# A change to a kernel

A Trainium2 kernel in raw Bass. Each change is traced through the code before it is run; then its result is given, and at the end why.

## The inputs

From the reference program:

~~~python
D_MODEL = 1024
BATCH = 1
SEQ = 256
DEPTH = 2
PLE_DIM = 256
ROPE_THETA = 10000.0
EPS = 1e-6
NEG_INF = -1e30
HEAD_DIM = 64
A_HEADS = 8
A_KV_GROUPS = 2
A_CMP_LEN = 32
A_CMP_STRIDE = 16
A_CMP_HIDDEN = 256
A_SEL_LEN = 64
A_TOPK = 16
A_WINDOW = 512
A_Q_CHUNK = 128
A_FORCE_BONUS = 1e4
B_HEADS = 8
B_KV_HEADS = 2
B_WINDOW = 128
B_BLOCK = 128
C_HEADS = 8
C_Q_RANK = 256
C_KV_RANK = 256
C_NOPE = 64
C_ROPE = 32
C_V = 64
C_Q_BLOCK = 128
D_FF = int(math.ceil(8 * D_MODEL / 3 / 256)) * 256
A_Q = A_HEADS * HEAD_DIM
A_KV = A_KV_GROUPS * HEAD_DIM
A_GATES = A_HEADS * 3
B_Q = B_HEADS * HEAD_DIM
B_KV = B_KV_HEADS * HEAD_DIM
IN_SIZES = (A_Q, A_KV, A_KV, A_KV, A_KV, A_KV, A_KV, A_GATES, B_Q, B_KV, B_KV, C_Q_RANK, C_KV_RANK, C_ROPE)
IN_COLS = sum(IN_SIZES)
A_OUT = A_HEADS * HEAD_DIM
B_OUT = B_HEADS * HEAD_DIM
C_OUT = C_HEADS * C_V
MEM_LEN = 256
CONV_WIDTH = 4
SSD_D_INNER = D_MODEL
SSD_HEAD_DIM = 64
SSD_HEADS = SSD_D_INNER // SSD_HEAD_DIM
SSD_GROUPS = 2
def setup_inputs(seed=0):
    out = dict(first_inputs(seed))
    for name, value in second_inputs(seed + 1).items():
        if name != "x":
            out[name + "_2"] = value
    return out
def setup_inputs(seed=0):
    import zlib
    import numpy as np
    out = dict(_drawn_inputs(seed))
    spreads = {}
    factors = {'a_cmp_pos_k': 5.27,
     'b_sinks': 5.005,
     'c_q_norm': 5.286,
     'c_kv_norm': 3.265,
     'ple_norm': 3.438,
     'norm_xattn_2': 8.0,
     'norm_mem_2': 8.0,
     'norm_ffn_2': 7.651,
     'norm_final_2': 8.698,
     'ssd_conv_b_2': 3.256,
     'ssd_norm_2': 4.419,
     'ml_conv_b_2': 4.407,
     'ml_i_bias_2': 64.0,
     'ml_norm_2': 7.428,
     'hgrn_lb_logits_2': 8.0,
     'hgrn_norm_2': 6.205}
    for name, (base, spread) in spreads.items():
        noise = np.random.default_rng([zlib.crc32(name.encode()), seed]).standard_normal(out[name].shape)
        drawn = base * np.exp(spread * noise) if base else spread * noise
        out[name] = __import__('jax').numpy.asarray(drawn.astype(out[name].dtype))
    for name, factor in factors.items():
        out[name] = (out[name] * factor).astype(out[name].dtype)
    return out
~~~

## The kernel

This version passes the check below. Parts that the changes do not touch are left out, as marked.

~~~python
from contextlib import ExitStack, contextmanager
import numpy as np
import concourse.bass as bass
from concourse import mybir
F32 = mybir.dt.float32
F32R = mybir.dt.float32r
I32 = mybir.dt.int32
U32 = mybir.dt.uint32
ALU = mybir.AluOpType
ACT = mybir.ActivationFunctionType
AX = mybir.AxisListType.X
P = 128
D = 1024
KT = D // P
T = 256
MT = T // P
# ... lines 17 to 19 left out
HD = 64
BLK = 512
CHUNK_BLOCKS = 4
CHUNK = BLK * CHUNK_BLOCKS
ARENA = 28600
SLOTS = 8
N_CMP = (T - 32) // 16 + 1
D_FF = 2816
FF_T = D_FF // P
# ... lines 29 to 35 left out
GROUPS = MT * SLOTS_PER_TOKEN // PER_GROUP
# ... lines 37 to 40 left out
    at, out = 0, {}
# ... lines 42 to 63 left out
CHUNKS_1 = sum(chunks_of(k, n) for _, k, n in STREAM_1)
# ... lines 65 to 67 left out
def bc(ap, shape):
    return ap.to_broadcast(list(shape))
class Chain:
    def __init__(self, eng, sem):
        self.eng, self.sem, self.n = eng, sem, 0
# ... lines 73 to 81 left out
    def __init__(self, k, n, chunk0, group0):
        self.k, self.n, self.chunk0, self.group0 = k, n, chunk0, group0
# ... lines 84 to 87 left out
    def __init__(self, k, ph, start, without=0):
        self.k, self.ph = k, ph
        self.first, self.last = ph.first_chunk, k.next_chunk - without
        self.done = {"high": self.first, "low": self.first}
        self.high, self.end = k.at_parts(start, self.HIGH_SLOTS, CHUNK)
# ... lines 93 to 103 left out
        whole = k.ring[:, v % SLOTS, :]
        dve.tensor_tensor(k.ring_low[v % SLOTS], whole, self.high[:, c % self.HIGH_SLOTS, :].bitcast(F32), ALU.subtract
                          ).then_inc(self.ph.sem("chunk_split"), 1)
    def first_high(self, act, count):
        for v in range(self.done["high"], self.first + count):
            self.chunk_high(act, v)
        self.done["high"] = max(self.done["high"], self.first + count)
    def first_low(self, dve, count):
        for v in range(self.done["low"], self.first + count):
            self.chunk_low(dve, v)
        self.done["low"] = max(self.done["low"], self.first + count)
    def high_for(self, act, lin, n, ahead=2):
        for v in self.upto("high", lin, n, ahead):
            self.chunk_high(act, v)
    def low_for(self, dve, lin, n, ahead=2):
        for v in self.upto("low", lin, n, ahead):
            self.chunk_low(dve, v)
    def upto(self, part, lin, n, ahead):
        end = min(lin.chunk0 + -(-(n + 1) * lin.k // CHUNK_BLOCKS) + ahead, self.last)
        begin, self.done[part] = self.done[part], max(end, self.done[part])
        return range(begin, end)
    def parts(self, v, block):
        cols = slice(block % CHUNK_BLOCKS * BLK, (block % CHUNK_BLOCKS + 1) * BLK)
        return (self.high[:, (v - self.first) % self.HIGH_SLOTS, cols], self.k.ring_low[v % SLOTS][:, cols])
class Operand:
    def __init__(self, ph, name, whole, high, low):
        self.whole, self.parts = whole, (high, low)
        self.high_ready, self.split_ready = ph.sem(name + "_high"), ph.sem(name + "_split")
    def make_high(self, act):
        act.activation(self.parts[0], self.whole, ACT.Copy).then_inc(self.high_ready, 1)
    def make_low(self, dve):
        dve.wait_ge(self.high_ready, 1)
        dve.tensor_tensor(self.parts[1], self.whole, self.parts[0].bitcast(F32), ALU.subtract).then_inc(self.split_ready, 1)
    def wait(self, pe):
        pe.wait_ge(self.split_ready, 1)
        return self.parts
class Phase:
    def __init__(self, kern, name, stack):
        self.kern, self.name, self.stack, self.sems = kern, name, stack, {}
        self.first_chunk, self.groups = kern.next_chunk, 0
    def sem(self, what):
        if what not in self.sems:
            self.sems[what] = self.kern.nc.alloc_semaphore(name=f"{self.name}_{what}_{self.kern.n_phases}")
        return self.sems[what]
    def linear(self, name, grouped=True):
# ... lines 149 to 151 left out
        lin = Linear(kt, n, k.next_chunk, self.groups)
# ... lines 153 to 157 left out
class Kernel:
    def __init__(self, nc, dram, stack):
        self.nc, self.dram, self.stack = nc, dram, stack
        self.n_phases = self.n_parts = 0
        self.stream, self.stream_at, self.next_chunk = STREAM_1, 0, 0
        self.layer = None
        self.cleared = []
        def sb(name, shape, dt=F32):
            return stack.enter_context(nc.sbuf_tensor(name, shape, dt))
# ... lines 167 to 172 left out
        self.par = sb("par", [P, PAR_W])
        self.gain_row = sb("gain_row", [P, D])
        self.ident = sb("ident", [P, P])
        self.ones = sb("ones", [P, P])
# ... lines 177 to 184 left out
        self.stat = sb("stat", [P, 8, 64])
# ... lines 186 to 189 left out
        self.hT_low = self.parts("hT_low", hT_offset, KT, T)[:]
        self.ps = stack.enter_context(nc.psum_tensor("ps", [P, 8, BLK], F32))
# ... lines 192 to 196 left out
    def at_parts(self, start, *shape):
        self.n_parts += 1
        end = start + int(np.prod(shape))
        assert end <= ARENA, (start, shape)
        return self.parts(f"parts{self.n_parts}", self.arena_offset + 4 * start, *shape)[:], end
# ... lines 202 to 210 left out
    def p1(self, name, n=None):
        a, w = P1[name]
        v = self.par[:, a:a + w]
        return v if n is None else v.rearrange("p (a b) -> p a b", a=n)
# ... lines 215 to 219 left out
    def phase(self, name):
        with ExitStack() as stack:
            ph = Phase(self, name, stack)
            yield ph
        self.n_phases += 1
    @contextmanager
    def engines(self, ph):
# ... lines 227 to 234 left out
    def uses_before(self, v):
        s = v % SLOTS
        if self.layer is not None:
            return self.layer * USES_1[s] + v // SLOTS
        return (DEPTH * USES_1[s] if self.stream is STREAM_2 else 0) + v // SLOTS
# ... lines 240 to 247 stand in the diff
                if a < CHUNKS_1:
                    source, uses = self.layer * CHUNKS_1 + a, self.uses_before(a)
                elif a >= VIRTUAL_1:
                    source, uses = (self.layer + 1) * CHUNKS_1 + (a - VIRTUAL_1), (self.layer + 1) * USES_1[s]
                else:
                    continue
            elif a < CHUNKS_2:
                source, uses = DEPTH * CHUNKS_1 + a, self.uses_before(a)
            else:
                continue
# ... lines 258 to 281 stand in the diff
            v = lin.chunk0 + block // CHUNK_BLOCKS
            if split:
                if block % CHUNK_BLOCKS == 0:
                    pe.wait_ge(ph.sem("chunk_split"), v - split.first + 1)
                high, low = split.parts(v, block)
# ... lines 287 to 306 left out
        last.then_inc(ph.sem("pair_done"), 1)
    def linear_piece(self, pe, ph, lin, xT, split, n, ks, fs, turned, done):
        g = lin.group0 + n
        pair = g % 2
        if g >= 2 and ks[0] == 0 and fs[0] == 0:
            pe.wait_ge(ph.sem(f"pair_free{pair}"), g // 2)
        frees = fs[-1] == 3
        for k in ks:
            if turned is not None:
                pe.wait_ge(turned.split_ready, k + 1)
            block = n * lin.k + k
            v = lin.chunk0 + block // CHUNK_BLOCKS
            pe.wait_ge(ph.sem("chunk_split"), v - split.first + 1)
            high, low = split.parts(v, block)
# ... lines 321 to 328 left out
            last.then_inc(ph.sem("pair_done" if done else "half_done"), 1)
    def take(self, eng, ph, lin, n, release=True):
        g = lin.group0 + n
        eng.wait_ge(ph.sem("pair_done"), g + 1)
        block = n * lin.k + lin.k - 1
        if release and lin.chunk_ends(block):
            eng.sem_inc(self.ring_free[(lin.chunk0 + block // CHUNK_BLOCKS) % SLOTS], 1)
        pair = g % 2
        return self.ps[:, 2 * pair:2 * pair + 2, :], ph.sem(f"pair_free{pair}")
    def keep_busy(self, pe, bank, count):
        for _ in range(count):
            pe.matmul(self.ps[:, bank, 0:2 * P], self.ident[:], self.causal[:], start=True, stop=True)
# ... lines 341 to 348 left out
    def turned(self, eng, ph, name, i, banks):
        eng.wait_ge(ph.sem(f"{name}_turned"), i + 1)
        return self.ps[:, banks[i % len(banks)], :]
    def root_table(self, act):
        act.activation(self.unit[:, 1:2], self.unit[:, 0:1], ACT.Sqrt)
    def rstd_vector_before(self, dve, ph, link, ss, ms, width, tag=""):
        ins = dve.tensor_scalar(ms, ss, 1.0 / width, EPS, ALU.mult, ALU.add)
        ins.then_inc(ph.sem("mean_ready" + tag), 1)
    def rstd_scalar(self, act, ph, link, ms, y, tag="", turn=1):
        act.wait_ge(ph.sem("mean_ready" + tag), turn)
        act.activation(y, ms, ACT.Sqrt).then_inc(ph.sem("rough_ready" + tag), 1)
    def rstd_vector_after(self, dve, ph, link, ms, y, t, tag="", turn=1):
# ... lines 361 to 366 left out
class Turned:
    def __init__(self, ph, sources, parts, diag=None, tag="mix_"):
        self.kern, self.sources, self.high, self.low, self.diag = ph.kern, sources, parts[0], parts[1], diag
        self.groups = len(sources) * KT // 2
        self.turned, self.high_ready, self.split_ready = (ph.sem(tag + what) for what in ("turned", "high_ready", "split_ready"))
        self.diag_ready = ph.sem(tag + "diag_ready") if diag is not None else None
    def bank(self, i):
        return self.kern.ps[:, 4 + i // 2 % 4, (i % 2) * T:(i % 2 + 1) * T]
    def turn(self, pe):
# ... lines 376 to 379 left out
        for j in range(self.groups):
            if j >= 4:
                pe.wait_ge(self.split_ready, 2 * (j - 4) + 2)
# ... lines 383 to 390 left out
            last.then_inc(self.turned, 1)
    def make_high(self, act):
        for i in range(2 * self.groups):
            act.wait_ge(self.turned, i // 2 + 1)
            gain = self.sources[i // KT][1]
            act.activation(self.high[:, i, :], self.bank(i), ACT.Copy, scale=gain[:, i % KT:i % KT + 1]).then_inc(self.high_ready, 1)
    def make_low(self, dve):
        for i in range(2 * self.groups):
            dve.wait_ge(self.high_ready, 2 * (i // 2) + 2)
            gain = self.sources[i // KT][1]
            dve.scalar_tensor_tensor(out=self.low[:, i, :], in0=self.bank(i), scalar=gain[:, i % KT:i % KT + 1],
                                     in1=self.high[:, i, :].bitcast(F32), op0=ALU.mult, op1=ALU.subtract).then_inc(self.split_ready, 1)
class Norm(Turned):
    def __init__(self, ph, x, gain, parts, diag, junk=None, tag="norm_", stat=0):
        super().__init__(ph, [(x, gain)], parts, diag[:, 0:MT * P].rearrange("p (m t) -> p m t", m=MT), tag)
        self.ph, self.x, self.tag = ph, x, tag
        flat = lambda a: self.kern.ps[:, a:a + 2, :].rearrange("p a b -> p (a b)")
        self.junk = junk or (flat(0), flat(2))
        self.ss, self.ms, self.y, self.t = (self.kern.stat[:, i, stat:stat + MT] for i in range(4))
        self.squares_summed = ph.sem(tag + "squares_summed")
    def squares(self, act):
        act.activation(self.junk[0], self.x[:, 0, :], ACT.Square, accum_out=self.ss[:, 0:1]).then_inc(self.squares_summed, 1)
        self.kern.rstd_scalar(act, self.ph, None, self.ms, self.y, self.tag)
    def statistics(self, dve, link):
        link(dve.tensor_tensor_reduce(self.junk[1], self.x[:, 1, :], self.x[:, 1, :], 1.0, 0.0, ALU.mult, ALU.add, self.ss[:, 1:2]))
        dve.wait_ge(self.squares_summed, 1)
        self.kern.rstd_vector_before(dve, self.ph, link, self.ss, self.ms, D, self.tag)
# ... lines 418 to 423 stand in the diff
        junk, _ = k.at(0, 2, D)
        with k.engines(ph) as block:
            @block.scalar
            def _(act):
                act.activation(junk[:, 0, :], k.x[:, 0, :], ACT.Square, accum_out=ss[:, 0:1]).then_inc(ph.sem("squares_summed"), 1)
                k.rstd_scalar(act, ph, None, ms, y)
            @block.vector
            def _(dve):
                link = Chain(dve, ph.sem("dve_chain"))
                link(dve.tensor_tensor_reduce(junk[:, 1, :], k.x[:, 1, :], k.x[:, 1, :], 1.0, 0.0, ALU.mult, ALU.add, ss[:, 1:2]))
                dve.wait_ge(ph.sem("squares_summed"), 1)
# ... lines 435 to 439 left out
def constants_phase(k):
    with k.phase("constants") as ph:
# ... lines 442 to 451 left out
        with k.engines(ph) as block:
            @block.sync
            def _(sp):
                sp.dma_start(posi, k.dram["positions"]).then_inc(ph.sem("positions_loaded"), 16)
                sp.dma_start(freq, k.dram["freq"]).then_inc(ph.sem("freq_loaded"), 16)
                sp.dma_start(k.x[:], k.dram["x"]).then_inc(ph.sem("x_loaded"), 16)
                sp.dma_start(k.par[:], k.dram["params"][0]).then_inc(ph.sem("par_loaded"), 16)
                for s in range(SLOTS):
                    sp.dma_start(k.ring[:, s, :], k.dram["stream"][s]).then_inc(k.ring_full[s], 16)
                sp.wait_ge(ph.sem("x_loaded"), 16)
                sp.wait_ge(ph.sem("par_loaded"), 16)
# ... lines 463 to 486 left out
                link = Chain(dve, ph.sem("dve_chain"))
# ... lines 488 to 506 left out
            def _(act):
                act.wait_ge(ph.sem("angles_ready"), 1)
                act.activation(k.rope[:, 0], red, ACT.Sin)
                act.activation(k.rope[:, 1], ang, ACT.Sin)
                act.wait_ge(ph.sem("unit_set"), 1)
                k.root_table(act)
def rotate(dve, link, x, out, cos, sin, t1, t2):
    _, mt, heads, width = x.shape
    half = width // 2
# ... lines 516 to 524 left out
class Tiles1:
    def __init__(self, k):
        a = 0
        self.gT, a = k.at(a, 24, T)
# ... lines 529 to 535 left out
        self.sgate, a = k.at(a, MT, 24)
        self.x_high, b = k.at_parts(a, KT, T)
        self.x_low, b = k.at_parts(b, KT, T)
        self.kcmpT, a = k.at(a, N_CMP)
        self.vcmp, a = k.at(a, 2, HD)
# ... lines 541 to 547 stand in the diff
        self.t1, a = k.at(a, MT, 8, 32)
        self.t2, a = k.at(a, MT, 8, 32)
        self.project_end = a
        self.qcT, a = k.at(shared, 8, T)
        self.kcT, a = k.at(a, 8, T)
# ... lines 553 to 568 left out
        self.merged_low, _ = k.at_parts(shared, KT, T)
        self.mergedT, a = k.at(shared, KT, T)
        self.tmp, a = k.at(a, 4, T)
        self.branch_end = a
        self.merged_high, _ = k.at_parts(0, KT, T)
        self.heads_high, b = k.at_parts(24 * T, 3, 4, T)
        assert b <= shared - 3 * 4 * T
def project_phase(k, z):
    with k.phase("project") as ph:
        lins = [ph.linear(n) for n in ("rot0", "rot1", "rot2", "values", "latents")]
        gates = ph.linear("gates")
# ... lines 580 to 582 left out
        parts = (z.x_high, z.x_low)
        split = Split(k, ph, z.project_end)
        norm = Norm(ph, k.x, k.p1("mix_norm"), parts, z.rot[:, 0].rearrange("p j h d -> p (j h d)"))
        with k.engines(ph) as block:
            @block.sync
            def _(sp):
                k.load_ahead(sp, ph)
                if k.layer == 0:
                    sp.dma_start(k.gain_row[:], k.dram["gain_rows"][0]).then_inc(ph.sem("gain_loaded"), 16)
                    sp.wait_ge(ph.sem("gain_loaded"), 16)
# ... lines 593 to 612 left out
            def _(dve):
                link = Chain(dve, ph.sem("dve_chain"))
# ... lines 615 to 636 left out
                for i in range(7):
                    bank = k.turned(dve, ph, "heads", i, [6, 7])
# ... lines 639 to 671 left out
        ss, ms, y, t = (k.stat[:, i, 0:4] for i in range(4))
# ... lines 673 to 679 left out
            def _(sp):
                k.load_ahead(sp, ph)
            @block.gpsimd
            def _(pool):
                pool.memset(z.win[0:HD, :, 2 * N_CMP:n4], 0.0).then_inc(ph.sem("windows_padded"), 1)
                pool.memset(z.win[HD:P, :, 0:2 * N_CMP], 0.0).then_inc(ph.sem("windows_padded"), 1)
# ... lines 686 to 692 left out
                act.sem_inc(ph.sem("squares_summed"), 1)
# ... lines 694 to 714 left out
                link = Chain(dve, ph.sem("dve_chain"))
# ... lines 716 to 724 left out
                dve.wait_ge(ph.sem("squares_summed"), 1)
# ... lines 726 to 741 left out
                dve.tensor_copy(z.hidT.rearrange("p j a n -> p (j a n)"), k.ps[:, 7, 0:2 * n4]).then_inc(ph.sem("hidden_ready"), 1)
# ... lines 743 to 789 left out
                pe.wait_ge(ph.sem("hidden_ready"), 1)
# ... lines 791 to 807 left out
    def __init__(self, q, key, value, n_keys, scale, out, mask=None, coef=None, sink=None, add=False,
                 contract=1, pieces=1, mixed=False):
        self.q, self.key, self.value, self.n_keys, self.scale, self.out = q, key, value, n_keys, scale, out
        self.mask, self.coef, self.sink, self.add = mask, coef, sink, add
# ... lines 812 to 818 left out
def attention_phase(k, name, batches, probs, probsT, sums, nmax, out_banks):
    nb = len(batches)
    with k.phase(name) as ph:
# ... lines 822 to 825 left out
        with k.engines(ph) as block:
# ... lines 827 to 869 left out
            def _(dve):
                link = Chain(dve, ph.sem("dve_chain"))
# ... lines 872 to 904 left out
                def scale(b):
# ... lines 906 to 936 left out
            def _(act):
                link = Chain(act, ph.sem("act_chain"))
# ... lines 939 to 948 left out
                def copy(b):
# ... lines 950 to 954 left out
                    tiles = len(bt.key_tiles)
                    act.activation(probsT[0:n, b % 2, 0:tiles].rearrange("p a h q -> p a (h q)"), k.ps[0:n, 4:4 + tiles, :],
                                   ACT.Copy).then_inc(ph.sem("probs_turned_copied"), 1)
                exps(0)
                exps(1)
                for b in range(nb):
# ... lines 961 to 1129 stand in the diff
                    dve.sem_inc(free, 1)
                    x_part = k.x[:, :, n * BLK:(n + 1) * BLK]
                    link(dve.tensor_tensor(x_part, x_part, part, ALU.add))
def first_layer(k):
    k.next_chunk, k.stream_at = 0, 0
# ... lines 1135 to 1138 left out
    gate = z.sgate.rearrange("p m (c h) -> p m c h", c=3)
    sinks = k.p1("sinks")
    group = lambda h: slice(HD * (h // 2), HD * (h // 2) + HD)
    for pair in range(2):
        for m in range(MT):
# ... lines 1144 to 1156 left out
            batches += [
                Batch(q_a, lambda h, c: z.kcmpT[group(h), :], lambda h, kt, j: z.vcmp[0:N_CMP, h // 2, :], N_CMP,
                      HD ** -0.5, outs[0], k.cmp_mask[:, m], both(gate[:, m, 0]), mixed=True),
                Batch(q_a, keys(0), vals(1), n_keys, HD ** -0.5, outs[0], causal, both(gate[:, m, 1]), add=True, mixed=True),
                Batch(q_a, keys(1), vals(2), n_keys, HD ** -0.5, outs[0], causal, both(gate[:, m, 2]), add=True, mixed=True),
                Batch(q_b, keys(2), vals(3), n_keys, HD ** -0.5, outs[1], band, sink=both(sinks), mixed=True),
                Batch(q_c, lambda h, c, n=n_keys, head=head: z.kcT[0:96, head(h), 0:n],
# ... lines 1164 to 1173 stand in the diff
        a = 0
        self.xcT, a = k.at(a, 20, T)
        self.xmT, a = k.at(a, KT, T + 3)
        self.z, a = k.at(a, MT, D)
        self.og, a = k.at(a, MT, D)
        self.small, a = k.at(a, MT, 24)
        h_high, _ = k.at_parts(a, KT, T)
        self.h_parts = (h_high, k.hT_low)
        self.yb, a = k.at(a, MT, D)
        self.ya, a = k.at(a, MT, D)
        self.shared = a
# ... lines 1185 to 1196 left out
        self.tmp, a = k.at(a, MT, 16)
        self.split = a
def even_mixer_phase(k, z):
    with k.phase("even_mixer") as ph:
# ... lines 1201 to 1216 left out
        ss, ms, y, t = (k.stat[:, i, 8:12] for i in range(4))
        parts = z.h_parts
        split = Split(k, ph, z.split)
        norm = Norm(ph, k.x, k.p2("norm_mix"), parts, z.og[:, 0, :])
        with k.engines(ph) as block:
            @block.sync
            def _(sp):
                k.load_ahead(sp, ph)
# ... lines 1225 to 1293 left out
            def _(pool):
                pool.memset(z.xbcT[:, :, 0:3], 0.0).then_inc(ph.sem("padded"), 1)
                pool.memset(z.xmT[:, :, 0:3], 0.0).then_inc(ph.sem("padded"), 1)
# ... lines 1297 to 1328 left out
                    act.sem_inc(ph.sem("squares_summed"), 1)
# ... lines 1330 to 1379 left out
                link = Chain(dve, ph.sem("dve_chain"))
# ... lines 1381 to 1475 left out
                dve.wait_ge(ph.sem("squares_summed"), 2)
# ... lines 1477 to 1480 left out
def mlstm_phase(k, z):
    with k.phase("mlstm") as ph:
        H, DH = 4, 256
# ... lines 1484 to 1496 left out
        tmp, mintra, bend, rmax, m_prev, wt, den, bmt = (st(8 + i) for i in range(8))
        tmp2 = tmp.rearrange("p (m h) -> p m h", m=MT)
        ss, ms, y, t = (st(16 + i) for i in range(4))
# ... lines 1500 to 1504 left out
            def _(sp):
                k.load_ahead(sp, ph)
# ... lines 1507 to 1541 left out
                act.sem_inc(ph.sem("squares_summed"), 1)
                k.rstd_scalar(act, ph, link, ms, y)
            @block.gpsimd
            def _(pool):
                pool.memset(v[:, :, :, DH:DH + 1], 1.0).then_inc(ph.sem("ones_column"), 1)
            @block.vector
            def _(dve):
                link = Chain(dve, ph.sem("dve_chain"))
# ... lines 1550 to 1619 left out
                dve.wait_ge(ph.sem("squares_summed"), 1)
# ... lines 1621 to 1704 left out
        lin = ph.linear(lin_name)
        mix_low, _ = k.at_parts(at, KT * len(sources), T)
        mix_high, a = k.at_parts(spare, KT * len(sources), T)
        split = Split(k, ph, a)
# ... lines 1709 to 1711 left out
            def _(sp):
                k.load_ahead(sp, ph)
            @block.tensor
            def _(pe):
                mix.turn(pe)
                k.linear_tok(pe, ph, lin, (mix_high, mix_low), split=split, turned=mix)
            @block.scalar
            def _(act):
                split.first_high(act, 1)
                mix.make_high(act)
                split.high_for(act, lin, 1)
                k.root_table(act)
            @block.vector
            def _(dve):
                split.first_low(dve, 1)
                mix.make_low(dve)
                add_to_x(k, dve, ph, lin, split)
# ... lines 1729 to 1732 left out
        self.h_parts = (h_high, k.hT_low)
        self.v, a = k.at(a, MT, D)
        self.gate, a = k.at(a, MT, D)
        self.kT, a = k.at(a, KT, T)
        self.qT, a = k.at(a, KT, T)
        self.kd, _ = k.at(a, MT, 8, P)
        self.fT, a = k.at(a, KT, T)
        self.state, _ = k.at(a, 3, 8, P)
# ... lines 1741 to 1750 left out
        self.split = a
# ... lines 1752 to 1756 left out
        parts = z.h_parts
        split = Split(k, ph, z.split)
        norm = Norm(ph, k.x, k.p2("norm_mix"), parts, z.gate[:, 0, :])
# ... lines 1760 to 1773 left out
            def _(sp):
                k.load_ahead(sp, ph)
# ... lines 1776 to 1820 left out
            def _(pool):
                link = Chain(pool, ph.sem("pool_chain"))
                link(pool.memset(z.reset, 1.0))
                link(pool.memset(z.reset.rearrange("p (c l) -> p c l", l=HD)[:, :, 0:1], 0.0))
                pool.sem_inc(ph.sem("reset_ready"), 1)
# ... lines 1826 to 2009 left out
            def _(sp):
                sp.dma_start(memory, k.dram["mem"]).then_inc(ph.sem("mem_loaded"), 16)
                k.load_ahead(sp, ph)
# ... lines 2013 to 2544 left out
                def _(sp):
                    sp.dma_start(dram["out"], k.x[:]).then_inc(ph.sem("stored"), 16)
                    sp.wait_ge(ph.sem("stored"), 16)
# ... lines 2548 to 2642 left out
~~~

## The check

Each version is built for the chip and then run in the instruction-level simulator with its race detector on. The run must end, and the outputs must be finite and agree with the reference within bounds. A version can fail by a data race, a semaphore race, a deadlock, NaN or inf, wrong values, a read of memory that it has not written, or a refusal by the build. The simulator fills memory that was never written with NaN and refuses most reads of bytes that still belong to an earlier tile.

## Change 1, to the kernel above

~~~diff
--- before.py
+++ after.py
@@ -240,8 +240,9 @@
     def wait_chunk(self, eng, v):
         uses = self.uses_before(v)
         eng.wait_ge(self.ring_full[v % SLOTS], uses * 16 + 16)
-    def load_ahead(self, sp, ph):
-        for v in range(ph.first_chunk, self.next_chunk):
+    def load_ahead(self, sp, ph, first=None, end=None):
+        end = self.next_chunk if end is None else end
+        for v in range(ph.first_chunk if first is None else first, end):
             a = v + SLOTS
             s = a % SLOTS
             if self.layer is not None:
@@ -258,24 +259,26 @@
             sp.wait_ge(self.ring_free[s], uses)
             sp.dma_start(self.ring[:, s, :], self.dram["stream"][source]
                          ).then_inc(self.ring_full[s], 16)
-        if self.layer is not None and self.next_chunk == CHUNKS_1:
+        if self.layer is not None and end == CHUNKS_1:
             for a in range(max(CHUNKS_1 + SLOTS, VIRTUAL_1), VIRTUAL_1 + SLOTS):
                 s = a % SLOTS
                 sp.wait_ge(self.ring_free[s], (self.layer + 1) * USES_1[s])
                 sp.dma_start(self.ring[:, s, :], self.dram["stream"][(self.layer + 1) * CHUNKS_1 + (a - VIRTUAL_1)]
                              ).then_inc(self.ring_full[s], 16)
-    def linear_tok(self, pe, ph, lin, xT, widths=None, split=None, turned=None):
+    def linear_tok(self, pe, ph, lin, xT, widths=None, split=None, turned=None, between={}):
         for n in range(lin.n):
-            self.linear_group(pe, ph, lin, xT, False, widths, split, n, turned)
-    def linear_T(self, pe, ph, lin, xT, split=None, turned=None):
+            self.linear_group(pe, ph, lin, xT, False, widths, split, n, turned, between)
+    def linear_T(self, pe, ph, lin, xT, split=None, turned=None, between={}):
         for n in range(lin.n):
-            self.linear_group(pe, ph, lin, xT, True, None, split, n, turned)
-    def linear_group(self, pe, ph, lin, xT, feature_major, widths, split, n, turned=None):
+            self.linear_group(pe, ph, lin, xT, True, None, split, n, turned, between)
+    def linear_group(self, pe, ph, lin, xT, feature_major, widths, split, n, turned=None, between={}):
         g = lin.group0 + n
         pair = g % 2
         if g >= 2:
             pe.wait_ge(ph.sem(f"pair_free{pair}"), g // 2)
         for k in range(lin.k):
+            if (n, k) in between:
+                between[n, k](pe)
             if turned is not None and n == 0:
                 pe.wait_ge(turned.split_ready, k + 1)
             block = n * lin.k + k
@@ -418,6 +421,43 @@
         self.kern.rstd_vector_after(dve, self.ph, link, self.ms, self.y, self.t, self.tag)
         for m in range(MT):
             dve.tensor_scalar(self.diag[:, m, :], self.kern.ident[:], self.y[:, m:m + 1], None, ALU.mult).then_inc(self.diag_ready, 1)
+class LateNorm:
+    HALF = KT // 2
+    def __init__(self, ph, x, gain, parts, junk, tag, stat=0):
+        self.ph, self.kern, self.x, self.gain, self.high, self.low, self.junk, self.tag = ph, ph.kern, x, gain, parts[0], parts[1], junk, tag
+        self.ss, self.ms, self.y, self.t = (self.kern.stat[:, i, stat:stat + MT] for i in range(4))
+        self.x_added, self.turned, self.high_ready, self.split_ready, self.squares_summed, self.root_ready = (
+            ph.sem(tag + what) for what in ("x_added", "turned", "high_ready", "split_ready", "squares_summed", "root_ready"))
+    def bank(self, i):
+        return self.kern.ps[:, 4 + i // 2, (i % 2) * T:(i % 2 + 1) * T]
+    def tiles(self, half):
+        return range(self.HALF * half, self.HALF * half + self.HALF)
+    def turn(self, pe, half):
+        pe.wait_ge(self.x_added, half + 1)
+        for i in self.tiles(half):
+            for m in range(MT):
+                last = pe.transpose(self.bank(i)[:, m * P:(m + 1) * P], self.x[:, m, i * P:(i + 1) * P], self.kern.ident[:])
+            if i % 2 == 1:
+                last.then_inc(self.turned, 1)
+    def make_high(self, act, half):
+        for i in self.tiles(half):
+            act.wait_ge(self.turned, i // 2 + 1)
+            act.activation(self.high[:, i, :], self.bank(i), ACT.Copy, scale=self.gain[:, i:i + 1]).then_inc(self.high_ready, 1)
+    def make_low(self, dve, half):
+        for i in self.tiles(half):
+            dve.wait_ge(self.high_ready, 2 * (i // 2) + 2)
+            dve.scalar_tensor_tensor(out=self.low[:, i, :], in0=self.bank(i), scalar=self.gain[:, i:i + 1],
+                                     in1=self.high[:, i, :].bitcast(F32), op0=ALU.mult, op1=ALU.subtract).then_inc(self.split_ready, 1)
+    def squares(self, act):
+        act.wait_ge(self.x_added, 2)
+        act.activation(self.junk[0], self.x[:, 0, :], ACT.Square, accum_out=self.ss[:, 0:1]).then_inc(self.squares_summed, 1)
+        self.kern.rstd_scalar(act, self.ph, None, self.ms, self.y, self.tag)
+    def statistics(self, dve, link):
+        link(dve.tensor_tensor_reduce(self.junk[1], self.x[:, 1, :], self.x[:, 1, :], 1.0, 0.0, ALU.mult, ALU.add, self.ss[:, 1:2]))
+        dve.wait_ge(self.squares_summed, 1)
+        self.kern.rstd_vector_before(dve, self.ph, link, self.ss, self.ms, D, self.tag)
+        self.kern.rstd_vector_after(dve, self.ph, link, self.ms, self.y, self.t, self.tag)
+        dve.sem_inc(self.root_ready, 1)
 def last_norm_phase(k, name):
     with k.phase(name) as ph:
         ss, ms, y, t = (k.stat[:, i, 0:MT] for i in range(4))
@@ -541,7 +581,7 @@
         self.vC, a = k.at(a, MT, 8, HD)
         self.oT_low, _ = k.at_parts(a, 3, 4, T)
         self.oT, a = k.at(a, 3, 4, T)
-        shared = a
+        shared = self.shared = a
         assert b <= shared
         self.rot, a = k.at(shared, MT, 3, 8, HD)
         self.kvc, a = k.at(a, MT, 2, P)
@@ -961,169 +1001,204 @@
                     copy(b)
                     if b + 2 < nb:
                         exps(b + 2)
-def branches_phase(k, z):
-    with k.phase("branches") as ph:
-        lins = [ph.linear(f"branch_{c}") for c in "abc"]
-        w_out = ph.linear("w_out")
-        heads = Operand(ph, "heads", z.oT, z.heads_high, z.oT_low)
-        merged = Operand(ph, "merged", z.mergedT, z.merged_high, z.merged_low)
-        split = Split(k, ph, z.branch_end)
-        with k.engines(ph) as block:
-            @block.sync
-            def _(sp):
-                k.load_ahead(sp, ph)
-            @block.tensor
-            def _(pe):
-                k.keep_busy(pe, 7, 12)
-                parts = heads.wait(pe)
-                for i, lin in enumerate(lins):
-                    k.linear_T(pe, ph, lin, [part[:, i] for part in parts], split)
-                k.linear_tok(pe, ph, w_out, merged.wait(pe), split=split)
-            @block.scalar
-            def _(act):
-                heads.make_high(act)
-                split.high_for(act, lins[2], 1)
-                act.wait_ge(ph.sem("merged_ready"), 1)
-                merged.make_high(act)
-                split.high_for(act, w_out, 1)
-                k.root_table(act)
-            @block.vector
-            def _(dve):
-                link = Chain(dve, ph.sem("dve_chain"))
-                heads.make_low(dve)
-                for i, lin in enumerate(lins):
-                    for n in range(2):
-                        split.low_for(dve, lin, n)
-                        pair, free = k.take(dve, ph, lin, n)
-                        x = pair.rearrange("p a (b t) -> p (a b) t", b=2)
-                        gate = z.gT[:, KT * i + 4 * n:KT * i + 4 * n + 4, :]
-                        part = z.mergedT[:, 4 * n:4 * n + 4, :]
-                        to = part if i == 0 else z.tmp
-                        dve.tensor_tensor(to, x, gate, ALU.mult).then_inc(free, 1)
-                        dve.wait_ge(free, (lin.group0 + n + 2) // 2)
-                        if i > 0:
-                            link(dve.tensor_tensor(part, part, z.tmp, ALU.add))
-                dve.sem_inc(ph.sem("merged_ready"), 1)
-                merged.make_low(dve)
-                add_to_x(k, dve, ph, w_out, split)
 def add_to_x(k, dve, ph, lin, split):
     for n in range(lin.n):
         split.low_for(dve, lin, n)
         pair, free = k.take(dve, ph, lin, n)
         x = k.x[:, :, n * BLK:(n + 1) * BLK]
         dve.tensor_tensor(x, pair, x, ALU.add).then_inc(free, 1)
-def ffn_phase(k, h_parts):
-    with k.phase("ffn") as ph:
-        lin, down = ph.linear("ffn_in"), ph.linear("ffn_down")
-        hidden_high, a = k.at_parts(KT * T, FF_T, T)
+def back_phase(k, z):
+    with k.phase("back") as ph:
+        lins = [ph.linear(f"branch_{c}") for c in "abc"]
+        w_out, ffn_in, down, gate, proj = (ph.linear(n) for n in ("w_out", "ffn_in", "ffn_down", "ple_gate", "ple_proj"))
+        high, a = k.at_parts(KT * T, KT, T)
+        g, _ = k.at(a, MT, D)
+        hidden_high, a = k.at_parts(a, FF_T, T)
         hidden_low, a = k.at_parts(a, FF_T, T)
+        assert a <= z.shared
+        p_low, _ = k.at_parts(z.shared, 2, T)
+        pT, a = k.at(z.shared, 2, T)
+        p_high, a = k.at_parts(a, 2, T)
+        assert a <= z.branch_end
+        split = Split(k, ph, z.branch_end)
+        scaled, a = k.at(split.end, 2, T)
+        silu, a = k.at(a, 2, 2, T)
         whole, a = k.at(a, 2, 2, T)
-        sig, a = k.at(a, 2, 2, T)
-        split = Split(k, ph, a)
-        norm = Norm(ph, k.x, k.p1("ffn_norm"), h_parts, whole.rearrange("p a b t -> p (a b t)"))
+        root_row, a = k.at(a, T)
+        diag = scaled.rearrange("p a t -> p (a t)")[:, 0:MT * P].rearrange("p (m t) -> p m t", m=MT)
+        junk = (silu.rearrange("p a b t -> p (a b t)"), whole.rearrange("p a b t -> p (a b t)"))
+        p = Operand(ph, "p", pT, p_high, p_low)
+        parts = (high, k.hT_low)
+        norm = LateNorm(ph, k.x, k.p1("ffn_norm"), parts, junk, "ffn_")
+        gate_norm = LateNorm(ph, k.x, k.p1("ple_norm"), parts, junk, "ple_", stat=8)
+        by_row = lambda ap: bc(ap.unsqueeze(1), [P, 2, T])
+        half = KT // 2
         with k.engines(ph) as block:
             @block.sync
             def _(sp):
-                k.load_ahead(sp, ph)
+                k.load_ahead(sp, ph, end=gate.chunk0)
+                sp.wait_ge(ph.sem("merged_split"), 2)
+                sp.wait_ge(ph.sem("pair_done"), ffn_in.group0 + 1)
+                sp.dma_start(pT, k.dram["pT"][k.layer]
+                             ).then_inc(ph.sem("p_loaded"), 16)
+                sp.wait_ge(gate_norm.split_ready, KT)
+                sp.dma_start(k.par[:], k.dram["params"][k.layer + 1]
+                             ).then_inc(ph.sem("par_loaded"), 16)
+                k.load_ahead(sp, ph, gate.chunk0)
+                sp.wait_ge(ph.sem("par_loaded"), 16)
             @block.tensor
             def _(pe):
-                norm.turn(pe)
-                k.linear_T(pe, ph, lin, h_parts, split, turned=norm)
-                pe.wait_ge(ph.sem("hidden_low"), lin.n)
-                k.linear_tok(pe, ph, down, (hidden_high, hidden_low), split=split)
+                def rows_of_root(pe):
+                    pe.wait_ge(norm.split_ready, KT)
+                    pe.wait_ge(ph.sem("diag_ready"), MT)
+                    for m in range(MT):
+                        last = pe.matmul(k.ps[:, 4, m * P:(m + 1) * P], k.ones[:], diag[:, m, :], start=True, stop=True)
+                    last.then_inc(ph.sem("root_spread"), 1)
+                k.keep_busy(pe, 7, 8)
+                for i, lin in enumerate(lins):
+                    pe.wait_ge(ph.sem("heads_split"), i + 1)
+                    k.linear_T(pe, ph, lin, (z.heads_high[:, i], z.oT_low[:, i]), split)
+                k.linear_tok(pe, ph, w_out, (z.merged_high, z.merged_low), split=split, between={
+                    (0, 0): lambda pe: pe.wait_ge(ph.sem("merged_split"), 1),
+                    (0, half): lambda pe: pe.wait_ge(ph.sem("merged_split"), 2),
+                    (1, 5): lambda pe: norm.turn(pe, 0)})
+                k.linear_T(pe, ph, ffn_in, parts, split, turned=norm, between={
+                    (0, half - 1): lambda pe: norm.turn(pe, 1),
+                    (1, 0): rows_of_root})
+                pe.wait_ge(ph.sem("hidden_low"), ffn_in.n)
+                k.linear_tok(pe, ph, down, (hidden_high, hidden_low), split=split, between={
+                    (1, FF_T - 5): lambda pe: gate_norm.turn(pe, 0)})
+                k.linear_tok(pe, ph, gate, parts, split=split, turned=gate_norm, between={
+                    (0, half - 1): lambda pe: gate_norm.turn(pe, 1)})
+                k.linear_tok(pe, ph, proj, p.wait(pe), split=split)
             @block.scalar
             def _(act):
+                def merged_high(n):
+                    act.wait_ge(ph.sem("merged_ready"), n + 1)
+                    cols = slice(half * n, half * n + half)
+                    act.activation(z.merged_high[:, cols, :], z.mergedT[:, cols, :], ACT.Copy).then_inc(ph.sem("merged_high"), 1)
                 def round_hidden(n):
                     act.wait_ge(ph.sem("hidden_ready"), n + 1)
                     act.activation(hidden_high[:, 2 * n:2 * n + 2, :], whole[:, n % 2], ACT.Copy).then_inc(ph.sem("hidden_high"), 1)
+                split.first_high(act, 1)
+                for i in range(3):
+                    act.activation(z.heads_high[:, i], z.oT[:, i], ACT.Copy).then_inc(ph.sem("heads_high"), 1)
+                split.high_for(act, lins[2], 0, 1)
+                k.root_table(act)
+                merged_high(0)
+                split.high_for(act, lins[2], 1, 1)
+                merged_high(1)
+                split.high_for(act, w_out, 1, 0)
+                norm.make_high(act, 0)
+                split.high_for(act, w_out, 1, 2)
+                norm.make_high(act, 1)
                 norm.squares(act)
-                split.first_high(act, 1)
-                norm.make_high(act)
-                for n in range(lin.n):
-                    split.high_for(act, lin, n)
+                for n in range(ffn_in.n):
+                    split.high_for(act, ffn_in, n)
                     if n >= 1:
                         round_hidden(n - 1)
-                    pair, _ = k.take(act, ph, lin, n)
-                    if n >= 2:
-                        act.wait_ge(ph.sem("hidden_ready"), n - 1)
-                    act.activation(sig[:, n % 2].rearrange("p a t -> p (a t)"), pair[:, 0, :], ACT.Silu
-                                   ).then_inc(ph.sem("gate_done"), 1)
-                round_hidden(lin.n - 1)
-                split.high_for(act, down, 1)
+                    act.wait_ge(ph.sem("gate_scaled"), n + 1)
+                    act.activation(silu[:, n % 2], scaled, ACT.Silu).then_inc(ph.sem("gate_done"), 1)
+                round_hidden(ffn_in.n - 1)
+                k.root_table(act)
+                act.wait_ge(ph.sem("p_loaded"), 16)
+                p.make_high(act)
+                split.high_for(act, down, 1, 0)
+                gate_norm.make_high(act, 0)
+                split.high_for(act, down, 1, 2)
+                gate_norm.make_high(act, 1)
+                gate_norm.squares(act)
+                act.wait_ge(gate_norm.root_ready, 1)
+                for n in range(2):
+                    split.high_for(act, gate, n)
+                    pair, free = k.take(act, ph, gate, n)
+                    for m in range(MT):
+                        last = act.activation(g[:, m, n * BLK:(n + 1) * BLK], pair[:, m, :], ACT.Sigmoid, scale=gate_norm.y[:, m:m + 1])
+                        if m < MT - 1:
+                            last.then_inc(ph.sem("gate_half"), 1)
+                    last.then_inc(free, 1)
                 k.root_table(act)
             @block.vector
             def _(dve):
                 link = Chain(dve, ph.sem("dve_chain"))
+                def heads_low(i):
+                    dve.wait_ge(ph.sem("heads_high"), i + 1)
+                    dve.tensor_tensor(z.oT_low[:, i], z.oT[:, i], z.heads_high[:, i].bitcast(F32), ALU.subtract
+                                      ).then_inc(ph.sem("heads_split"), 1)
+                def merged_low(n):
+                    dve.wait_ge(ph.sem("merged_high"), n + 1)
+                    cols = slice(half * n, half * n + half)
+                    dve.tensor_tensor(z.merged_low[:, cols, :], z.mergedT[:, cols, :], z.merged_high[:, cols, :].bitcast(F32), ALU.subtract
+                                      ).then_inc(ph.sem("merged_split"), 1)
                 def low_of_hidden(n):
                     dve.wait_ge(ph.sem("hidden_high"), n + 1)
                     high = hidden_high[:, 2 * n:2 * n + 2, :]
                     dve.tensor_tensor(hidden_low[:, 2 * n:2 * n + 2, :], whole[:, n % 2], high.bitcast(F32), ALU.subtract
                                       ).then_inc(ph.sem("hidden_low"), 1)
+                def add_block(lin, n, done):
+                    pair, free = k.take(dve, ph, lin, n)
+                    x = k.x[:, :, n * BLK:(n + 1) * BLK]
+                    dve.tensor_tensor(x, pair, x, ALU.add).then_inc(free, 1)
+                    dve.wait_ge(free, (lin.group0 + n + 2) // 2)
+                    dve.sem_inc(done, 1)
+                split.first_low(dve, 1)
+                for i in range(3):
+                    heads_low(i)
+                for i, lin in enumerate(lins):
+                    for n in range(2):
+                        split.low_for(dve, lin, n, 2 if (i, n) < (2, 0) else 1)
+                        pair, free = k.take(dve, ph, lin, n)
+                        x = pair.rearrange("p a (b t) -> p (a b) t", b=2)
+                        gates = z.gT[:, KT * i + 4 * n:KT * i + 4 * n + 4, :]
+                        part = z.mergedT[:, 4 * n:4 * n + 4, :]
+                        to = part if i == 0 else z.tmp
+                        dve.tensor_tensor(to, x, gates, ALU.mult).then_inc(free, 1)
+                        dve.wait_ge(free, (lin.group0 + n + 2) // 2)
+                        if i > 0:
+                            link(dve.tensor_tensor(part, part, z.tmp, ALU.add))
+                        if i == 2:
+                            dve.sem_inc(ph.sem("merged_ready"), 1)
+                            merged_low(n)
+                split.low_for(dve, w_out, 1, 0)
+                add_block(w_out, 0, norm.x_added)
+                norm.make_low(dve, 0)
+                split.low_for(dve, w_out, 1, 1)
+                add_block(w_out, 1, norm.x_added)
+                split.low_for(dve, w_out, 1, 2)
+                norm.make_low(dve, 1)
                 norm.statistics(dve, link)
-                split.first_low(dve, 1)
-                norm.make_low(dve)
-                for n in range(lin.n):
-                    split.low_for(dve, lin, n)
+                for m in range(MT):
+                    dve.tensor_scalar(diag[:, m, :], k.ident[:], norm.y[:, m:m + 1], None, ALU.mult).then_inc(ph.sem("diag_ready"), 1)
+                split.low_for(dve, ffn_in, 0)
+                dve.wait_ge(ph.sem("root_spread"), 1)
+                link(dve.tensor_copy(root_row, k.ps[:, 4, 0:T]))
+                for n in range(ffn_in.n):
+                    split.low_for(dve, ffn_in, n)
                     if n >= 1:
                         low_of_hidden(n - 1)
-                    pair, free = k.take(dve, ph, lin, n, release=False)
-                    up = pair[:, 1, :].rearrange("p (a t) -> p a t", a=2)
+                    pair, free = k.take(dve, ph, ffn_in, n)
+                    if n >= 1:
+                        dve.wait_ge(ph.sem("gate_done"), n)
+                    dve.tensor_tensor(scaled, pair[:, 0, :].rearrange("p (a t) -> p a t", a=2), by_row(root_row), ALU.mult
+                                      ).then_inc(ph.sem("gate_scaled"), 1)
+                    up = whole[:, n % 2]
+                    dve.tensor_tensor(up, pair[:, 1, :].rearrange("p (a t) -> p a t", a=2), by_row(root_row), ALU.mult).then_inc(free, 1)
+                    dve.wait_ge(free, (ffn_in.group0 + n + 2) // 2)
                     dve.wait_ge(ph.sem("gate_done"), n + 1)
-                    if n >= 2:
-                        dve.wait_ge(ph.sem("hidden_low"), n - 1)
-                    dve.tensor_tensor(whole[:, n % 2], up, sig[:, n % 2], ALU.mult).then_inc(ph.sem("hidden_ready"), 1)
-                    dve.wait_ge(ph.sem("hidden_ready"), n + 1)
-                    dve.sem_inc(free, 1)
-                low_of_hidden(lin.n - 1)
-                add_to_x(k, dve, ph, down, split)
-def ple_phase(k, h_parts):
-    with k.phase("ple") as ph:
-        gate, proj = ph.linear("ple_gate"), ph.linear("ple_proj")
-        g, a = k.at(KT * T, MT, D)
-        p_low, _ = k.at_parts(a, 2, T)
-        pT, a = k.at(a, 2, T)
-        p_high, a = k.at_parts(a, 2, T)
-        p = Operand(ph, "p", pT, p_high, p_low)
-        split = Split(k, ph, a)
-        norm = Norm(ph, k.x, k.p1("ple_norm"), h_parts, g[:, 0, :])
-        with k.engines(ph) as block:
-            @block.sync
-            def _(sp):
-                sp.dma_start(pT, k.dram["pT"][k.layer]
-                             ).then_inc(ph.sem("p_loaded"), 16)
-                sp.wait_ge(norm.split_ready, KT)
-                sp.dma_start(k.par[:], k.dram["params"][k.layer + 1]
-                             ).then_inc(ph.sem("par_loaded"), 16)
-                k.load_ahead(sp, ph)
-                sp.wait_ge(ph.sem("par_loaded"), 16)
-            @block.tensor
-            def _(pe):
-                norm.turn(pe)
-                k.linear_tok(pe, ph, gate, h_parts, split=split, turned=norm)
-                k.linear_tok(pe, ph, proj, p.wait(pe), split=split)
-            @block.scalar
-            def _(act):
-                norm.squares(act)
-                split.first_high(act, 1)
-                norm.make_high(act)
+                    dve.tensor_tensor(up, up, silu[:, n % 2], ALU.mult).then_inc(ph.sem("hidden_ready"), 1)
+                low_of_hidden(ffn_in.n - 1)
+                p.make_low(dve)
+                split.low_for(dve, down, 1, 0)
+                add_block(down, 0, gate_norm.x_added)
+                gate_norm.make_low(dve, 0)
+                split.low_for(dve, down, 1, 1)
+                add_block(down, 1, gate_norm.x_added)
+                split.low_for(dve, down, 1, 2)
+                gate_norm.make_low(dve, 1)
+                gate_norm.statistics(dve, link)
+                split.low_for(dve, gate, 1)
                 for n in range(2):
-                    split.high_for(act, gate, n)
-                    if n == 0:
-                        act.wait_ge(ph.sem("p_loaded"), 16)
-                        p.make_high(act)
-                    pair, free = k.take(act, ph, gate, n)
-                    act.activation(g[:, :, n * BLK:(n + 1) * BLK], pair, ACT.Sigmoid).then_inc(free, 1)
-                k.root_table(act)
-            @block.vector
-            def _(dve):
-                link = Chain(dve, ph.sem("dve_chain"))
-                norm.statistics(dve, link)
-                split.first_low(dve, 1)
-                norm.make_low(dve)
-                split.low_for(dve, gate, 1)
-                p.make_low(dve)
-                for n in range(2):
-                    dve.wait_ge(ph.sem(f"pair_free{n}"), 1)
+                    dve.wait_ge(ph.sem("pair_free%d" % ((gate.group0 + n) % 2)), (gate.group0 + n) // 2 + 1)
                     pair, free = k.take(dve, ph, proj, n)
                     part = g[:, :, n * BLK:(n + 1) * BLK]
                     link(dve.tensor_tensor(part, pair, part, ALU.mult))
@@ -1164,10 +1239,7 @@
                       lambda h, kt, j, head=head: z.vC[:, kt, head(h), :], n_keys, 96 ** -0.5, outs[2], causal, mixed=True),
             ]
     attention_phase(k, "attention", batches, z.probs, z.probsT, z.sum, z.nmax, [k.ps[:, 6:7, :], k.ps[:, 7:8, :]])
-    branches_phase(k, z)
-    h_parts = (k.at_parts(0, KT, T)[0], k.hT_low)
-    ffn_phase(k, h_parts)
-    ple_phase(k, h_parts)
+    back_phase(k, z)
     assert k.stream_at == len(STREAM_1) and k.next_chunk == CHUNKS_1
 class TilesEven:
     def __init__(self, k):
~~~

### Trace

1. Hunks in order.
 - `load_ahead` gains `first`/`end`; its tail test uses `end`.
 - `linear_tok`/`linear_T`/`linear_group` gain `between`, a hook run before block (n, k).
 - `LateNorm` is new: transposes x unscaled into banks 4 to 7, two tiles per bank; its own semaphores per tag; stat columns at `stat`.
 - `self.shared` is kept on Tiles1.
 - `branches_phase`, `ffn_phase` and `ple_phase` become `back_phase`: one Split, one pair numbering, new arena layout, the p load, still on the sync queue, moved behind `load_ahead(sp, ph, end=gate.chunk0)`.
 - `first_layer` calls `back_phase`.

2. Numbering. Three branches give groups 0 to 5, w_out 6 and 7. ffn_in has 5632/512 = 11 groups (8 to 18), down 19 and 20, gate 21 and 22, proj 23 and 24. In chunks of four blocks: w_out 16 blocks, 4 chunks; ffn_in 88, 22 chunks; down 22 x 2 = 44, 11 chunks; gate 16, 4 chunks; proj 2 x 2 = 4, 1 chunk. The stream ends with proj, by `k.next_chunk == CHUNKS_1`, so CHUNKS_1 = gate.chunk0 + 5.

3. Are the waits on pairs right? Group 8 waits `pair_free0` >= 4, met by groups 0, 2, 4, 6; group 9 waits `pair_free1` >= 4, met by 1, 3, 5, 7. In ffn_in the vector engine waits (8 + 2)//2 = 5 after group 8, its fifth increment. For the proj multiply, group 21 is pair 1 and asks 21//2 + 1 = 11: groups 1, 3, ..., 21 are eleven. The counts agree.

4. Can the hooks at w_out stall? At (1, 5) PE waits `x_added` >= 1. The vector engine first does `split.low_for(dve, w_out, 1, 0)`, through the last of the four w_out chunks, which PE needed at (1, 4) anyway. Then `add_block(w_out, 0, ...)` waits `pair_done` 7, already earned by PE. `norm.make_low(dve, 0)` follows ACT's `make_high(act, 0)`, which follows the turn. At ffn_in (0, 3) PE waits `x_added` 2; the vector engine needs `pair_done` 8 and ffn_in chunk 0, which ACT's `high_for(act, w_out, 1, 2)` supplies. Progress holds here.

5. Do banks 4 to 7 collide? ACT waits `turned` i//2 + 1, given after both tiles of a bank. The vector engine waits `high_ready` 2*(i//2)+2, after both ACT reads of it. `rows_of_root` waits `norm.split_ready` KT before writing bank 4, and `gate_norm.turn` waits an `x_added` that the vector engine raises after copying bank 4. Three readers and writers, each fenced.

6. Root row and ffn_in. `diag` lies in `scaled`; PE reads it, then raises `root_spread`, awaited before `scaled` is first written. The vector engine asks `low_for(dve, ffn_in, 0)` before `root_spread`: chunks 0 to 3, with ACT making 2 and 3 after `norm.squares`, while PE finishes group 0 unhindered. In the n loop: `scaled` at n waits `gate_done` n; `silu[:, n % 2]` at n follows `round_hidden(n - 1)`, i.e. `hidden_ready` n; `whole[:, n % 2]` at n follows `hidden_high` n, past the copy of n - 2. For n = 0, 5 and 10 these hold. ScalarE and VectorE queues are strict FIFO, as the Trainium skill's PSUM page says, so `scaled`'s read of the pair's first bank precedes the `free` increment on the following instruction.

7. Arena. `high` at 2048 to 4096 lies over gT, consumed before `x_added`; merged_high at 0 to 2048 stays for PE. hidden parts run 4096 to 15360, past gT and heads_high, all consumed by then. Whether 15360 <= `z.shared`, and whether the end fits ARENA, depends on tile lines left out; no total can be formed.

8. When can p arrive? The sync queue runs `k.load_ahead(sp, ph, end=gate.chunk0)` first, and only afterwards `sp.dma_start(pT, ...)`. For each v the loop takes a = v + 8, and for a < CHUNKS_1 issues `sp.wait_ge(self.ring_free[s], uses)` with uses = layer*USES_1[s] + a//8: chunk v must be released. Let down's chunks be d0 to d10, with gate.chunk0 = d11 and CHUNKS_1 = d16. The bound a < d16 makes the loop wait for releases of every v up to d7. For v = d2, a = d10, below CHUNKS_1, so no `continue` spares it. So p cannot be requested before PE has consumed d7, block 28 to 31, in the second group of down.

9. Who needs p before that? ACT, after `round_hidden(ffn_in.n - 1)`: `act.wait_ge(ph.sem("p_loaded"), 16)`, then `p.make_high(act)`, and only then `split.high_for(act, down, 1, 0)`. The vector engine likewise does `p.make_low(dve)`, which waits `high_ready`, before `split.low_for(dve, down, 1, 0)`. How many down chunks were split earlier? The last call is `high_for(act, ffn_in, 10)`: end = ffn_in.chunk0 + 22 + 2, so d0 and d1 only; `low_for(dve, ffn_in, 10)` has the same end. Nothing else splits down chunks.

10. Can PE get past d1 regardless? In `linear_group`, at block 8 of down, `pe.wait_ge(ph.sem("chunk_split"), v - split.first + 1)` needs d2's split, from the vector engine. It stands in `p.make_low`, behind ACT, behind `p_loaded`, behind sync, behind release of d2, which needs PE. The take in `add_block(down, 0, ...)` also comes later than `p.make_low`. The hidden release lines cannot rightly release d2 before PE uses it: its bytes would be overwritten with d10 unsplit. The cycle closes on every schedule, with no dependence on HIGH_SLOTS.

11. Remaining places. `par` is reloaded after `gate_norm.split_ready` KT, when the gains have been read. g overlaps hidden_high, and its first write follows `gate_norm.root_ready`, hence after down. These would hold but come after the stall.

12. Weighing: a cycle of four queues, sync, ACT, vector and PE, at the third chunk of ffn_down in the first layer, is certain. A space refusal stays possible but unsupported by printed lines, and no race was found earlier. The forecast is that the run never ends: a deadlock at `p_loaded`.

Verdict before the run: it deadlocks (chance of passing: 4 in 100).

### Result

The version deadlocked.

~~~text
DeadlockException: Deadlock detected!
simulate(): machine quiescent with 52 timeline(s) still parked — deadlock:
  core 0 I-2869: parked on SemWait { wait: SyncWait { sync_type: semaphore, id: 130, ant_name: Some("ring_free6"), wait_mode: sem_ge_imm, wait_value: Some(8), wait_reg: None }, receive_overhead_ns: 0 }
  core 0 I-4489: parked on SemWait { wait: SyncWait { sync_type: semaphore, id: 218, ant_name: Some("back_chunk_split_4"), wait_mode: sem_ge_imm, wait_value: Some(35), wait_reg: None }, receive_overhead_ns: 29 }
~~~

## Trying a fix

Steps 8 to 10 hold. Of the phase's chunks, 6 + 4 + 22 precede d0, so `back_chunk_split_4` at 35 asks for d2 (32 + 2 + 1). `ring_free6` at 8 in layer 0 is likely chunk 70's reload, behind d2. The p load must leave sync before any wait for a release of down.

~~~diff
--- before.py
+++ after.py
@@ -1037,9 +1037,10 @@
             @block.sync
             def _(sp):
-                k.load_ahead(sp, ph, end=gate.chunk0)
+                k.load_ahead(sp, ph, end=ffn_in.chunk0)
                 sp.wait_ge(ph.sem("merged_split"), 2)
                 sp.wait_ge(ph.sem("pair_done"), ffn_in.group0 + 1)
                 sp.dma_start(pT, k.dram["pT"][k.layer]
                              ).then_inc(ph.sem("p_loaded"), 16)
+                k.load_ahead(sp, ph, ffn_in.chunk0, gate.chunk0)
                 sp.wait_ge(gate_norm.split_ready, KT)
                 sp.dma_start(k.par[:], k.dram["params"][k.layer + 1]
~~~

Before the p load, sync now waits only for releases through w_out, for `merged_split` 2 and for `pair_done` 9. The ring then holds the first eight ffn_in chunks, more than group 0 and its split-ahead need. `merged_split` 2 and `pair_done` 9 still protect the reused bytes. The two ranges meet at `ffn_in.chunk0`, so no chunk is lost or doubled. The remaining risk is the unexercised code after down: the gate's split `Sigmoid`, parameter reload and left-out release lines. Passing is more likely than not. Chance of passing: 77 in 100.

The patched version passed the check.

The run confirms the cure: p is requested before sync waits on any ffn_in or down release, and the run ended in the simulator (not run on a chip). The price is that ring refills freed by ffn_in wait behind `pair_done` 9. "Before any wait for a release of down" is too strict: d0 and d1 were already split, so PE could consume both without p. Reading `ring_free6` as chunk 70's reload guesses at left-out lines.

## Why change 1 failed

The deciding rule comes from the code: each queue meets its waits in order, so a load inherits every wait in front of it. Before the change `ple_phase` issued `sp.dma_start(pT, ...)` ahead of its `k.load_ahead(sp, ph)`, and no engine in `ffn_phase` waited for p. The Trainium skill's page on debugging hangs lists unsatisfiable semaphore waits as a cause, so a chip would hang too (not run).

The trace in hindsight. The forecast was right, and steps 8 to 10 decided it. Step 10 rested partly on left-out lines for when `ring_free` is raised; the parked `ring_free6` wait agrees with it. The open space doubt of step 7 is settled, since the build succeeded and the simulator ran. The first run stopped inside down, so the later places of step 11 were first exercised by the patched version, which passed the check.

To carry over. When a load is moved behind a ring-prefetch loop on one in-order queue, find the last chunk whose release that loop awaits, and check that nothing which must happen before that release, on any engine, waits for the load.
